# A change to a kernel

A Trainium2 kernel in raw Bass. Each change is traced through the code before it is run; then its result is given, and at the end why.

## The inputs

From the reference program:

~~~python
D_MODEL = 1024
BATCH = 1
SEQ = 1024
DEPTH = 1
N_MEM = 256
Q_BLOCK = 128
RMS_EPS = 1e-6
NEG_INF = -1e30
ROPE_THETA = 10000.0
POS_OFFSET_MAX = 1024
DIFF_HEADS = 8
DIFF_HALF_DIM = 32
DIFF_V_DIM = 2 * DIFF_HALF_DIM
DIFF_QK_WIDTH = DIFF_HEADS * 2 * DIFF_HALF_DIM
DIFF_WIDTH = DIFF_HEADS * DIFF_V_DIM
MLA_HEADS = 8
MLA_Q_RANK = 256
MLA_KV_RANK = 128
MLA_NOPE_DIM = 64
MLA_ROPE_DIM = 32
MLA_QK_DIM = MLA_NOPE_DIM + MLA_ROPE_DIM
MLA_V_DIM = 64
MLA_WIDTH = MLA_HEADS * MLA_V_DIM
MIX_WIDTH = DIFF_WIDTH + MLA_WIDTH
IN_SPLITS = (DIFF_QK_WIDTH,
             2 * DIFF_QK_WIDTH,
             2 * DIFF_QK_WIDTH + DIFF_WIDTH,
             2 * DIFF_QK_WIDTH + DIFF_WIDTH + MLA_Q_RANK,
             2 * DIFF_QK_WIDTH + DIFF_WIDTH + MLA_Q_RANK + MLA_KV_RANK)
IN_PROJ_WIDTH = IN_SPLITS[-1] + MLA_ROPE_DIM
MEM_HEADS = 4
MEM_HEAD_DIM = 128
MEM_WIDTH = MEM_HEADS * MEM_HEAD_DIM
N_GROUPS = 4
EXPERTS_PER_GROUP = 8
N_EXPERTS = N_GROUPS * EXPERTS_PER_GROUP
def setup_inputs(seed=0):
    out = dict(first_inputs(seed))
    for name, value in second_inputs(seed + 1).items():
        if name != "x":
            out[name + "_2"] = value
    return out
def setup_inputs(seed=0):
    import zlib
    import numpy as np
    out = dict(_drawn_inputs(seed))
    spreads = {}
    factors = {'diff_lambda_k2': 7.369,
     'norm_cross_g': 5.804,
     'norm_mem_g': 4.333,
     'b_group_router': 11.488,
     'b_expert_router': 3.342,
     'fox_q_gain_2': 7.179,
     'fox_k_gain_2': 8.0,
     'mlstm_i_bias_2': 200.0,
     'mlstm_h_gain_2': 4.057,
     'swa_q_gain_2': 8.0,
     'swa_k_gain_2': 8.0,
     'swa_sinks_2': 200.0,
     'rel_bias_2': 3.206}
    for name, (base, spread) in spreads.items():
        noise = np.random.default_rng([zlib.crc32(name.encode()), seed]).standard_normal(out[name].shape)
        drawn = base * np.exp(spread * noise) if base else spread * noise
        out[name] = jnp.asarray(drawn.astype(out[name].dtype))
    for name, factor in factors.items():
        out[name] = (out[name] * factor).astype(out[name].dtype)
    return out
~~~

## The kernel

This version passes the check below. Parts that the changes do not touch are left out, as marked.

~~~python
from contextlib import ExitStack
import numpy as np
import concourse.bass as bass
from concourse import mybir
F32 = mybir.dt.float32
F32R = mybir.dt.float32r
I32 = mybir.dt.int32
U32 = mybir.dt.uint32
ALU = mybir.AluOpType
ACT = mybir.ActivationFunctionType
AX = mybir.AxisListType.X
P = 128
S = 1024
D = 1024
ST = S // P
KD = D // P
HALF = 512
EPS = 1e-6
NEG = -1e30
DIFF_HEADS, DIFF_HALF, DIFF_V = 8, 32, 64
DIFF_QK = DIFF_HEADS * 2 * DIFF_HALF
DIFF_W = DIFF_HEADS * DIFF_V
MLA_HEADS, MLA_QR, MLA_KVR, NOPE, ROPE, MLA_V = 8, 256, 128, 64, 32, 64
MLA_QK = NOPE + ROPE
# ... lines 25 to 29 left out
MEM_T, MEM_HEADS, MEM_HD = 256, 4, 128
# ... lines 31 to 41 left out
HD = 64
# ... lines 43 to 78 left out
class Core:
    def __init__(self, nc, ctx, dram, out, scratch):
        self.nc, self.ctx, self.dram, self.out = nc, ctx, dram, out
# ... lines 82 to 84 left out
        self.banks = [[ctx.enter_context(nc.semaphore(f"bank{n}_{i}")) for i in range(SEMS)] for n in range(2)]
        self.bank, self.taken = 0, 0
# ... lines 87 to 130 left out
        self.ident = sb("ident", [P, P])
# ... lines 132 to 145 left out
    def ps(self, name, shape, ctx):
        return ctx.enter_context(self.nc.psum_tensor(self.unused(name), shape, F32))
    def phase(self):
        self.bank, self.taken = 1 - self.bank, 0
# ... lines 150 to 206 left out
    steps(0, per_round, before=False, own=True)
# ... lines 208 to 211 left out
def norm_turn(k, phase, X, tiles, gain, HT, rows_out=None, rows_gain=None, save=None):
    nc = k.nc
    pairs = tiles // 2
    with k.phase() as ctx:
        junk = [k.sb(f"{phase}_junk{b}", [P, D], ctx=ctx) for b in range(2)]
        scaled = [k.sb(f"{phase}_scaled{b}", [P, D], ctx=ctx) for b in range(2)]
        turned = [k.ps(f"{phase}_turned{b}", [P, KD, P], ctx) for b in range(2)]
# ... lines 219 to 229 left out
        def _(act):
# ... lines 231 to 240 left out
            def scale_rows(i, b, t):
# ... lines 242 to 244 left out
                nc.scalar.activation(scaled[b][:], row_of(X, t), ACT.Copy,
                                     scale=k.rstd[:, bass.ds(t, 1)]).then_inc(scaled_ready, 1)
# ... lines 247 to 251 left out
        def _(dve):
            dve.sem_inc(stored, 1)
            link = k.own("dve", dve)
            for i in range(pairs):
                if i:
                    dve.wait_ge(odd_squares, i)
                nc.vector.tensor_tensor_reduce(out=junk[1][:], in0=X[:, 2 * i + 1, :], in1=X[:, 2 * i + 1, :],
                                               scale=1.0, scalar=0.0, op0=ALU.mult, op1=ALU.add,
# ... lines 260 to 266 left out
            def apply_gain(i, b, t):
# ... lines 268 to 270 left out
                target = plain[b][:, :, :] if paired else HT[:, :, bass.ds(t * P, P)]
# ... lines 272 to 281 left out
        if paired:
            @block.gpsimd
            def _(pool):
                pool.sem_inc(lows1, 1)
                with pool.Fori(0, pairs) as i:
                    pool.wait_ge(highs, 2 * i + 2)
                    pool.sem_inc(passed, 1)
                    cols = bass.ds((2 * i + 1) * P, P)
# ... lines 290 to 331 left out
def project_rows(k, phase, w, n_chunks, src, kc, dest, scale=1.0, gain=None, tokens=S, low=None, column_scale=None):
    nc = k.nc
    to_dram = not isinstance(dest, tuple)
    with k.phase() as ctx:
# ... lines 336 to 353 left out
        def chunks(engine, body, start=0):
# ... lines 355 to 377 left out
        def _(pe):
# ... lines 379 to 381 left out
            def multiply(j, b, r, sum_last):
                pe.wait_ge(*((split, 2 * j + 2 + 4) if paired else (w_in[b], 16 * r + 16)))
                pe.wait_ge(evacuated, j + 1)
                for c in range(kc):
                    if c == 2 and sum_last:
                        sum_squares(j - 1)
                    for at in range(0, tokens, HALF):
                        to = min(at + HALF, tokens)
# ... lines 390 to 407 left out
        def _(act):
# ... lines 409 to 414 left out
            def leave(j, b, r):
                act.wait_ge(products, j + 1 + 2)
                if gain is not None:
# ... lines 418 to 422 left out
                    nc.scalar.activation(norm[:], norm[:], ACT.Exp, scale=-0.5).then_inc(rooted, 1)
                elif low is not None:
                    act.wait_ge(stored[b], 32 * r + 16)
                    nc.scalar.activation(stage[b][:], acc[b][:, 0:tokens], ACT.Copy,
                                         scale=column_scale[:, bass.ds(j, 1)]).then_inc(highs, 1)
                elif to_dram:
                    act.wait_ge(stored[b], 16 * r + 16)
                    nc.scalar.activation(stage[b][:], acc[b][:, 0:tokens], ACT.Copy, scale=scale).then_inc(evacuated, 1)
                else:
                    nc.scalar.activation(dest[0][:, bass.ds(j, 1), :].rearrange("p a s -> p (a s)"),
                                         acc[b][:, 0:tokens], ACT.Copy, scale=scale).then_inc(evacuated, 1)
# ... lines 434 to 584 left out
        rows = [k.sb(f"{phase}_rows{b}", [P, S], ctx=ctx) for b in range(2)]
        acc = [k.ps(f"{phase}_acc{b}", [P, S], ctx) for b in range(2)]
        turned = [k.ps(f"{phase}_turned{b}", [P, ST, P], ctx) for b in range(2)]
# ... lines 588 to 659 left out
def first_tokens(k, H, vd, row_weights):
    nc = k.nc
    RING = 7
    with k.phase() as ctx:
# ... lines 664 to 674 left out
        turned = [k.ps(f"ft_turned{b}", [P, KD, P], ctx) for b in range(2)]
# ... lines 676 to 695 left out
        def _(sp):
# ... lines 697 to 724 left out
            for name, (row, count) in GAIN_ROWS.items():
                if name in doubled:
                    for half in range(2):
                        sp.dma_start(gain_rows[row:row + 1, half * 64:half * 64 + 64], k.dram[name]).then_inc(gains_in, 16)
# ... lines 729 to 731 left out
        def _(pool):
# ... lines 733 to 738 left out
            for h in range(DIFF_HEADS):
                half = (h % 2) * HD
# ... lines 741 to 751 left out
        def _(pe):
# ... lines 753 to 761 left out
            nc.tensor.transpose(gains_turned[:, 0:first_count], gain_rows[0:first_count, :],
                                k.ident[0:first_count, 0:first_count]).then_inc(gain_turns, 1)
# ... lines 764 to 781 left out
            for t in range(1, ST):
# ... lines 783 to 791 left out
                if t == ST - 2:
                    pe.wait_ge(gains_in, 16 * n_loads)
                    pe.wait_ge(gains_copied, 1)
                    nc.tensor.transpose(gains_turned[:, :], gain_rows[:, :], k.ident[0:N_GAINS, 0:N_GAINS]).then_inc(gain_turns, 1)
        @block.scalar
        def _(act):
# ... lines 798 to 808 left out
            def scale_rows(t):
# ... lines 810 to 812 left out
                nc.scalar.activation(scaled[t % 2][:], k.X[:, t, :], ACT.Copy, scale=k.rstd[:, t:t + 1]).then_inc(scales, 1)
# ... lines 814 to 908 left out
def first_rows(k, H, vm, heads, raw):
    nc = k.nc
    N, N_LATENT, KPE, FIRST_DIFF, HEADS_BEHIND = 12, 3, 3, 4, 5
    scale = MLA_QK ** -0.5
    with k.phase() as ctx:
# ... lines 914 to 923 left out
        cols = k.sb("cols", [P, 4], ctx=ctx)
        latent = [k.X[:, c, :] for c in range(3)]
# ... lines 926 to 931 left out
        turned = [k.X[:, c, :] for c in (3, 5)]
# ... lines 933 to 946 left out
        half = ROPE // 2
# ... lines 948 to 1022 left out
        def _(pe):
# ... lines 1024 to 1038 left out
            def head(h):
# ... lines 1040 to 1046 left out
                for c in range(2):
                    for n in range(2):
                        nc.tensor.matmul(q_ps[:, n * HALF:(n + 1) * HALF], wq[:, c, h, :], latent[c][:, n * HALF:(n + 1) * HALF],
                                         start=(c == 0), stop=(c == 1))
                for n in range(2):
                    last = nc.tensor.matmul(k_ps[n * NOPE:(n + 1) * NOPE, n * HALF:(n + 1) * HALF], wn[:, h, :],
                                            latent[2][:, n * HALF:(n + 1) * HALF], start=True, stop=True)
                last.then_inc(head_products, 1)
            def value_rows(v):
                pe.wait_ge(*left(N + v - 2))
                for n in range(2):
                    t = 2 * v + n
                    last = nc.tensor.matmul(acc[v % 2][:, n * HALF:(n + 1) * HALF], latent[2][:, t * P:(t + 1) * P],
# ... lines 1060 to 1091 left out
        def _(act):
# ... lines 1093 to 1098 left out
            def leave(j):
                act.wait_ge(products, j + 1)
                if j < N_LATENT:
                    nc.scalar.activation(latent[j], acc[j % 2][:], ACT.Copy)
# ... lines 1103 to 1105 left out
                elif j >= FIRST_DIFF:
# ... lines 1107 to 1110 left out
                    nc.scalar.activation(stage[j % 2][:], acc[j % 2][:], ACT.Copy, scale=k.q_scale[:, m:m + 1]).then_inc(stage_highs, 1)
            def leave_head(h):
# ... lines 1113 to 1122 left out
                nc.scalar.activation(qs[b][0:NOPE, :], q_ps[0:NOPE, :], ACT.Copy, scale=scale).then_inc(nopes, 1)
# ... lines 1124 to 1127 left out
            for j in range(N):
# ... lines 1129 to 1136 left out
                if j == 2:
# ... lines 1138 to 1140 left out
                    nc.scalar.activation(norm, norm, ACT.Exp, scale=-0.5).then_inc(rooted, 1)
            leave_head(MLA_HEADS - 1)
        @block.vector
        def _(dve):
# ... lines 1145 to 1151 left out
            def angles():
                angle = k.rot
                dve.wait_ge(cols_turned, 1)
                link(v.tensor_copy(cols[:], q_ps[:, 0:4]))
                link(v.tensor_scalar(angle[:], angle[:], cols[:, 0:1], None, ALU.mult))
                link(v.tensor_scalar(turns, angle[:], 1.0 / (2 * np.pi), cols[:, 1:2], ALU.mult, ALU.add))
# ... lines 1158 to 1162 left out
                for piece in (c1, c2, c3):
                    link(v.scalar_tensor_tensor(out=angle[:], in0=turns, scalar=-piece, in1=angle[:], op0=ALU.mult, op1=ALU.add))
                link(v.tensor_scalar(angle[:], angle[:], cols[:, 2:3], 3.1415925, ALU.add, ALU.min))
                v.tensor_scalar(angle[:], angle[:], -3.1415925, None, ALU.max).then_inc(angle_made, 1)
            def scale_angles():
                dve.wait_ge(angle_made, 2)
                link(v.tensor_scalar(k.rot[:], k.rot[:], cols[:, 3:4], None, ALU.mult))
# ... lines 1170 to 1173 left out
            def latent_norm():
                dve.wait_ge(sums, 1)
                for n, (ps, width) in enumerate(((q_ps, MLA_QR), (k_ps, MLA_KVR))):
                    v.tensor_scalar(norm[:, n, :], ps[:], 1.0 / width, EPS, ALU.mult, ALU.add).then_inc(meaned, 1)
                dve.wait_ge(rooted, 2)
                gains = (k.gain("mla_q_norm_g", 0, 1), k.gain("mla_q_norm_g", 1, 1), k.gain("mla_kv_norm_g"))
                for c in range(3):
                    v.scalar_tensor_tensor(out=latent[c], in0=latent[c], scalar=gains[c], in1=norm[:, c // 2, :],
# ... lines 1182 to 1205 left out
            def value_rows(u):
                dve.wait_ge(vm_products, u + 1)
                for n in range(2):
                    v.tensor_copy(vm[:, 2 * u + n, :], acc[u % 2][:, n * HALF:(n + 1) * HALF]).then_inc(values, 1)
# ... lines 1210 to 1212 left out
            for n in range(2):
                v.tensor_tensor_reduce(out=lam_junk[:, n, :], in0=lams[:, 2 * n, :], in1=lams[:, 2 * n + 1, :],
                                       scale=1.0, scalar=0.0, op0=ALU.mult, op1=ALU.add,
# ... lines 1216 to 1256 left out
def twin_attention(k, heads, vd, vm, mix, spare):
    nc = k.nc
    N, MAPS, SLOTS_SB = DIFF_HEADS * ST, 3, 9
    ORDER = (0, 7, 1, 6, 2, 5, 3, 4)
    PER_PAIR = 6
    with k.phase() as ctx:
        dq, dk, lq, lk, load = heads
        first_map = [k.sb(f"twin_first{n}", [P, S], ctx=ctx) for n in range(MAPS)]
        second_map = [k.sb(f"twin_second{n}", [P, S], ctx=ctx) for n in range(2)]
        latent_map = [k.sb(f"twin_latent{n}", [P, S], ctx=ctx) for n in range(2)]
        turned_sb = [*(spare[n // 2][:, n % 2 * 4:n % 2 * 4 + 4, :] for n in range(4)),
                     *(k.sb(f"twin_pt{n}", [P, 4, P], ctx=ctx)[:, :, :] for n in range(4, SLOTS_SB))]
        out_sb = k.sb("twin_out_cols", [P, S], ctx=ctx)
        least = k.sb("twin_least", [P, 8, 3], ctx=ctx)
# ... lines 1271 to 1277 stand in the diff
            "twin", "products shifted diff_exps latent_exps weighed mixed turns copied values out_copied row_turns inverted scaled first_highs first_lows latent_highs latent_lows")
        block = ctx.enter_context(nc.Block())
        def tile_of(kind, n):
            return ORDER[n % ST] if kind == "diff" else ST - 1 - ORDER[n % ST]
        pieces, first_piece, last_piece = [], {}, {}
        for n in range(N):
            for kind in ("latent", "diff"):
                chunks = tile_of(kind, n) + 1
                first_piece[kind, n] = len(pieces)
# ... lines 1287 to 1300 stand in the diff
        bank_user_before = {item: order_of_turns[i - 2] for i, item in enumerate(order_of_turns) if i >= 2}
        def freed(item):
            kind, p = bank_user_before[item]
            return (scaled, p + 1) if kind == "rows" else (copied, p + 1)
        def slot_freed(p):
            pair, place = divmod(p - SLOTS_SB, PER_PAIR)
# ... lines 1307 to 1312 stand in the diff
            return 3 * n + m
        @block.sync
        def _(sp):
            load(sp, 1)
            for h in range(2, DIFF_HEADS):
                sp.wait_ge(products, score_of((h - 2) * ST + ST - 1, 2) + 1)
                load(sp, h)
        @block.gpsimd
        def _(pool):
            for h in range(1, DIFF_HEADS):
# ... lines 1323 to 1329 left out
        @block.tensor
        def _(pe):
            def score(n, m):
                h, b = n // ST, n // ST % 2
                kind, rows = ("diff", 3 * DIFF_HALF) if m < 2 else ("latent", MLA_QK)
                parts = ((dq[b][m], dk[b][m]),) if m < 2 else ((lq[b][0], lk[b][0]), (lq[b][0], lk[b][1]), (lq[b][1], lk[b][0]))
                t, s = tile_of(kind, n), score_of(n, m)
# ... lines 1337 to 1348 stand in the diff
                source = first_map[n % MAPS] if kind == "diff" else latent_map[n % 2]
                pe.wait_ge(mixed if kind == "diff" else latent_exps, n + 1)
                for p in pieces_of(kind, n):
                    _, _, start, end = pieces[p]
                    if ("piece", p) in bank_user_before:
                        pe.wait_ge(*freed(("piece", p)))
                    for c in range(start, end):
                        last = nc.tensor.transpose(turned[bank_of["piece", p]][:, c - start, :], source[:, c * P:(c + 1) * P], k.ident[:])
                    last.then_inc(turns, 1)
# ... lines 1358 to 1380 stand in the diff
                    score(n, 0)
                if 4 <= n <= N + 3:
# ... lines 1383 to 1392 stand in the diff
                    turn_probs("latent", n - 1)
        @block.vector
        def _(dve):
            def shift(n, m):
                kind = "diff" if m < 2 else "latent"
                w, s = width(kind, n), score_of(n, m)
                dve.wait_ge(products, s + 1)
                if m == 0:
                    if n >= MAPS:
                        dve.wait_ge(turns, last_piece["diff", n - MAPS] + 1)
                    target, bias, scale = first_map[n % MAPS], k.dist[tile_of(kind, n)][:, 0:w], 2.0 ** -(n // ST + 1)
                elif m == 1:
                    if n >= 2:
                        dve.wait_ge(mixed, n - 1)
                    target, bias, scale = second_map[n % 2], k.dist[tile_of(kind, n)][:, 0:w], 2.0 ** -(n // ST + 1)
                else:
# ... lines 1409 to 1415 stand in the diff
                h, t, st = n // ST, tile_of("diff", n), n % 8
                w = width("diff", n)
                dve.wait_ge(diff_exps, n + 1)
                nc.vector.reciprocal(factor[:, st, 0:1], sums[:, 1, h % 2, t:t + 1]).then_inc(weighed, 1)
                dve.wait_ge(weighed, 2 * n + 1)
                nc.vector.tensor_scalar(factor[:, st, 1:2], sums[:, 0, h % 2, t:t + 1], k.neg_lambda[:, 0:1],
                                        factor[:, st, 0:1], ALU.mult, ALU.mult).then_inc(weighed, 1)
                dve.wait_ge(weighed, 2 * n + 2)
                nc.vector.scalar_tensor_tensor(out=first_map[n % MAPS][:, 0:w], in0=second_map[n % 2][:, 0:w],
                                               scalar=factor[:, st, 1:2], in1=first_map[n % MAPS][:, 0:w],
                                               op0=ALU.mult, op1=ALU.add).then_inc(mixed, 1)
            def scale_rows(h, a):
# ... lines 1428 to 1435 left out
                nc.vector.tensor_tensor(mix[:, tiles, :].rearrange("p t (m n) -> p t m n", m=2)[:, :, :, h * HD:(h + 1) * HD],
                                        turned[bank_of["rows", 2 * h + a]][:, :, :].rearrange("p t (m n) -> p t m n", m=2),
                                        inverse[:, :, tiles].rearrange("p m (t o) -> p t m o", o=1).broadcast_to([P, 4, 2, HD]),
                                        ALU.mult).then_inc(scaled, 1)
            for n, (high, raw) in enumerate((lq[0], lk[0])):
                dve.wait_ge(first_highs, n + 1)
                nc.vector.tensor_tensor(raw[0:MLA_QK, :], raw[0:MLA_QK, :].bitcast(F32), high[0:MLA_QK, :],
                                        ALU.subtract).then_inc(first_lows, 1)
            for n in range(STEPS):
                if n < N:
# ... lines 1446 to 1455 stand in the diff
        def _(act):
            def exponentials(n, m):
                kind = "diff" if m < 2 else "latent"
                w, h = width(kind, n), n // ST
                act.wait_ge(shifted, score_of(n, m) + 1)
                p = (first_map[n % MAPS], second_map[n % 2], latent_map[n % 2])[m][:, 0:w]
                t = tile_of(kind, n)
                last = nc.scalar.activation(p, p, ACT.Exp, scale=-1.0, bias=least[:, n % 8, m:m + 1],
                                            accum_out=sums[:, m, h % 2, t:t + 1])
                if m:
                    last.then_inc(diff_exps if m == 1 else latent_exps, 1)
            def copy_turned(kind, n):
                for p in pieces_of(kind, n):
                    _, _, start, end = pieces[p]
                    act.wait_ge(turns, p + 1)
                    if p >= SLOTS_SB:
# ... lines 1472 to 1482 stand in the diff
            for n in range(STEPS):
                if 2 <= n <= N + 1:
# ... lines 1485 to 1492 stand in the diff
                    exponentials(n, 1)
                    exponentials(n, 2)
def memory_views(W):
    kv, rest = W
    return kv, rest[:, 0:2, :], rest[:, 2:6, :]
def mixed_queries(k, qt, mem_t, W, memory, w, factor, gain):
    nc = k.nc
    x_view = k.dram["x"].rearrange("a (t p) d -> p (a t) d", p=P)
    GROUPS_D = DIFF_HEADS
    with k.phase() as ctx:
# ... lines 1503 to 1508 left out
        rows = [k.sb(f"mix_rows{n}", [P, D], ctx=ctx) for n in range(2)]
# ... lines 1510 to 1547 left out
        def _(pe):
            def turn_in(t):
# ... lines 1550 to 1552 left out
                for c in range(KD):
                    last = nc.tensor.transpose(turned_in[:, c, :], rows[t % 2][:, c * P:(c + 1) * P], k.ident[:])
# ... lines 1555 to 1566 left out
            def turn_out(t):
                pe.wait_ge(scaled_out, t + 1)
                pe.wait_ge(lows_out, t)
                for c in range(KD):
                    last = nc.tensor.transpose(turned_out[:, c, :], scaled[:, c * P:(c + 1) * P], k.ident[:])
# ... lines 1572 to 1581 left out
            def turn_query(t):
                pe.wait_ge(q_steps, 2 * t + 1)
                for h in range(MEM_HEADS):
                    last = nc.tensor.transpose(q_turned[:, h, :], q_rows[:, h * P:(h + 1) * P], k.ident[:])
                last.then_inc(q_turns, 1)
            def turn_memory(t):
# ... lines 1588 to 1591 left out
                for c in range(KD):
                    last = nc.tensor.transpose(turned_in[:, c, :], rows[t][:, c * P:(c + 1) * P], k.ident[:])
# ... lines 1594 to 1611 left out
        def _(act):
            def weight(c):
                act.wait_ge(w_in[c % RING], 16 * (c // RING) + 16)
                nc.scalar.activation(W[0][:, c, :], raw[c % RING], ACT.Copy, scale=row_gain(c)).then_inc(w_highs, 1)
            def query_weight(c):
                act.wait_ge(w_in[c // 2], 48 if c // 2 + RING < KD else 32)
                nc.scalar.activation(Q[0][:, c, :], q_raw(c), ACT.Copy, scale=gain[:, c:c + 1]).then_inc(w_highs, 1)
# ... lines 1619 to 1629 left out
            def latent_scale(t):
# ... lines 1631 to 1633 left out
                nc.scalar.activation(rows[t % 2][:, DIFF_W:], k.X[:, t, DIFF_W:], ACT.Copy,
                                     scale=rstd_in[:, t, GROUPS_D:GROUPS_D + 1]).then_inc(latent_rows, 1)
# ... lines 1636 to 1640 left out
            def norm_out(t):
# ... lines 1642 to 1651 left out
                nc.scalar.activation(scaled[:], k.X[:, t, :], ACT.Copy, scale=k.rstd[:, t:t + 1]).then_inc(scaled_out, 1)
# ... lines 1653 to 1657 left out
            def query_rows(t):
# ... lines 1659 to 1661 left out
                nc.scalar.activation(q_rows[:], q_acc[:], ACT.Copy, scale=MEM_HD ** -0.5).then_inc(q_steps, 1)
# ... lines 1663 to 1667 left out
            def memory_scales():
# ... lines 1669 to 1676 left out
                for t in range(2):
                    nc.scalar.activation(rows[t][:], mem[:, t, :], ACT.Copy, scale=mem_stats[:, 3, t:t + 1]).then_inc(step["scales"], 1)
# ... lines 1679 to 1837 left out
def first_mixer(k):
    with ExitStack() as ctx:
# ... lines 1840 to 1846 left out
        H = pair(k, "mix_h", [P, KD, S], ctx)
# ... lines 1848 to 1853 left out
def memory_tiles(k, qt, mem_t, gained, memory, logits):
# ... lines 1855 to 1857 left out
    with k.phase() as ctx:
# ... lines 1859 to 1873 left out
        scores = k.ps("cross_scores", [P, MEM_HEADS, MEM_T], ctx)
        shared = k.ps("cross_shared", [P, 2 * MEM_HEADS, P], ctx)
        acc = k.ps("cross_acc", [P, D], ctx)
        turned = k.ps("cross_turned", [P, KD, P], ctx)
# ... lines 1878 to 1925 left out
        def _(pe):
# ... lines 1927 to 1940 left out
            def score(t):
                pe.wait_ge(shifted, t)
# ... lines 1943 to 1947 left out
            def turn_probs(t):
                pe.wait_ge(weighed, t + 1)
                pe.wait_ge(head_lows, t)
                if t >= 3:
                    pe.wait_ge(routed_out, t - 2)
                for c in range(2 * MEM_HEADS):
                    last = nc.tensor.transpose(shared[:, c, :], probs[t % 2][:, c // 2, c % 2 * P:(c % 2 + 1) * P], k.ident[:])
                last.then_inc(p_turns, 1)
            def multiply(t):
# ... lines 1957 to 1962 left out
                last.then_inc(values, 1)
# ... lines 1964 to 2006 left out
        def _(act):
# ... lines 2008 to 2014 left out
            def copy_probs(t):
                act.wait_ge(p_turns, t + 1)
                act.wait_ge(values, t)
# ... lines 2018 to 2021 left out
            def head_high(t):
                act.wait_ge(values, t + 1)
                act.wait_ge(products, t)
                nc.scalar.activation(mixed[0][:, :, :], head_cols, ACT.Copy).then_inc(head_highs, 1)
            def exponentials(t):
                act.wait_ge(shifted, t + 1)
                nc.scalar.activation(probs[t % 2][:, :, :], probs[t % 2][:, :, :], ACT.Exp).then_inc(exps, 1)
            def scale_rows(t):
# ... lines 2030 to 2033 left out
                nc.scalar.activation(scaled[t % 2][:], k.X[:, t, :], ACT.Copy, scale=k.rstd[:, t:t + 1]).then_inc(scaled_rows, 1)
# ... lines 2035 to 2056 left out
        def _(dve):
# ... lines 2058 to 2060 left out
            def shift(t):
# ... lines 2062 to 2064 left out
                nc.vector.tensor_reduce(stats[t % 2][:, 0, :], scores[:, :, :], AX, ALU.max).then_inc(maxed, 1)
                dve.wait_ge(maxed, t + 1)
                nc.vector.tensor_tensor(probs[t % 2][:, :, :], scores[:, :, :], across(stats[t % 2][:, 0, :]),
                                        ALU.subtract).then_inc(shifted, 1)
# ... lines 2069 to 2085 left out
            def weigh(t):
                p, st = probs[t % 2], stats[t % 2]
                dve.wait_ge(exps, t + 1)
                nc.vector.tensor_reduce(st[:, 1, :], p[:, :, :], AX, ALU.add).then_inc(summed, 1)
                dve.wait_ge(summed, 2 * t + 1)
                nc.vector.reciprocal(st[:, 2, :], st[:, 1, :]).then_inc(summed, 1)
                dve.wait_ge(summed, 2 * t + 2)
                nc.vector.tensor_tensor(p[:, :, :], p[:, :, :], across(st[:, 2, :]), ALU.mult).then_inc(weighed, 1)
# ... lines 2094 to 2140 left out
def route(k, logits, slots, weights, spare_rows, slot_of_block, rows, raw, first_up, load_main):
    nc = k.nc
    E, G, EG = EXPERTS, GROUPS, PER_GROUP
    with k.phase() as ctx:
# ... lines 2145 to 2156 left out
        both, upto = sb("both", [P, E, ST], F32R), sb("upto", [P, E, ST], F32R)
# ... lines 2158 to 2177 left out
        made, rounded, shifted, exped, hot_made, ranked, blocks_made, tokens_made, lanes_made, tabled = k.sems(
# ... lines 2179 to 2216 left out
        def _(act):
            nc.scalar.activation(ones_r[:], k.ones[:], ACT.Copy).then_inc(rounded, 1)
            act.wait_ge(shifted, 1)
# ... lines 2220 to 2224 left out
            act.wait_ge(shifted, 2)
# ... lines 2226 to 2233 left out
            for t in range(ST):
                nc.scalar.activation(by_choice[1][:, t, :, :], by_choice[0][:, t, :, :], ACT.Copy,
                                     scale=tokens[:, t:t + 1]).then_inc(tokens_made, 1)
        @block.vector
        def _(dve):
# ... lines 2239 to 2242 left out
            v.tensor_tensor(e_sum[:, :, :], of_groups, along(group_max[:], G), ALU.subtract).then_inc(shifted, 1)
# ... lines 2244 to 2251 left out
            for c in range(2):
                link(v.tensor_reduce(best[c][:], own_e[:, :, :], AX, ALU.max))
                if c:
                    v.tensor_tensor(ratio[:], best[1][:], best[0][:], ALU.subtract).then_inc(shifted, 1)
# ... lines 2256 to 2326 left out
def run_experts(k, slot_of_block, spare_rows, rows, raw, raw_down, first_up, load_main, slots, ahead):
    nc = k.nc
    N = len(SEQUENCE)
    with k.phase() as ctx:
# ... lines 2331 to 2338 left out
        turned = k.ps("moe_turned", [P, KD, BLK], ctx)
# ... lines 2340 to 2459 left out
        def _(act):
# ... lines 2461 to 2468 left out
            def store(i):
# ... lines 2470 to 2472 left out
                cols = slice(0, D if i + 1 < N else HALF)
                nc.scalar.activation(y[i % 2][:, cols], down[:, cols], ACT.Copy).then_inc(y_ready, 1)
                act.wait_ge(y_ready, i + 1)
                kept = stored[i % 2] if i + 2 < N else k.last_expert_rows_out
                act.dma_start(y_out[SEQUENCE[i]][:, cols], y[i % 2][:, cols]).then_inc(kept, 16)
# ... lines 2478 to 2518 left out
        def _(dve):
# ... lines 2520 to 2535 left out
            def weigh(i):
                dve.wait_ge(silus, i + 1)
                if i:
                    dve.wait_ge(h_turns, i)
                nc.vector.tensor_tensor(hidden[:, :, :], up[i % 2][:, 1, :].rearrange("p (q c) -> p c q", c=2),
                                        silu[i % 2][:, :, :], ALU.mult).then_inc(hiddens, 1)
# ... lines 2542 to 2598 left out
    for col, at, n in ((C_FV, 0, 256), (C_SV, 256, 128), (C_MV, 384, 256)):
# ... lines 2600 to 2609 left out
def mixer_rows(k, HT, vm, biases, sinks, spare, raw, first_lower):
# ... lines 2611 to 2619 left out
    N = len(chunks)
# ... lines 2621 to 2625 left out
    with k.phase() as ctx:
# ... lines 2627 to 2631 left out
        bias = k.sb("pr_bias", [H, 3], ctx=ctx)
        index = k.sb("wb_index", [B, 1], ctx=ctx)
# ... lines 2634 to 2636 left out
        rows = k.sb("wb_rows", [8, W2], ctx=ctx)
# ... lines 2638 to 2646 left out
        cols = k.ps("pr_cols", [P, 2, ST, H], ctx)
# ... lines 2648 to 2672 left out
        def _(sp):
# ... lines 2674 to 2727 left out
            for n, name in enumerate(("fox_f_bias_2", "mlstm_i_bias_2", "mlstm_f_bias_2")):
                sp.dma_start(bias[:, n:n + 1], k.dram[name].rearrange("l h -> h l")).then_inc(bias_in, 16)
# ... lines 2730 to 2760 left out
        def _(pool):
# ... lines 2762 to 2765 left out
            nc.gpsimd.iota(index[:], [[0, 1]], 0, 1, allow_small_or_imprecise_dtypes=True).then_inc(wb_made, 1)
# ... lines 2767 to 2770 left out
            for at, to, value in runs:
                nc.gpsimd.memset(bucket[:, at:to], float(value)).then_inc(bucketed, 1)
# ... lines 2773 to 2836 left out
        def _(act):
# ... lines 2838 to 2857 left out
            def roots(j):
# ... lines 2859 to 2862 left out
                nc.scalar.activation(norm[:], norm[:], ACT.Exp, scale=-0.5).then_inc(rooted, 1)
            def soften(n, step):
# ... lines 2865 to 2868 left out
                elif step == 1:
                    act.wait_ge(logged, 3 * n + 1)
                    nc.scalar.activation(logs[n], logs[n], ACT.Exp, scale=-1.0).then_inc(logged, 1)
                else:
                    act.wait_ge(logged, 3 * n + 2)
                    nc.scalar.activation(logs[n], logs[n], ACT.Ln, bias=1.0).then_inc(logged, 1)
# ... lines 2875 to 2889 left out
        def _(dve):
# ... lines 2891 to 2906 left out
            def gate_step(step):
                if step == 0:
                    dve.wait_ge(bias_in, 48)
                    dve.wait_ge(copied, 3)
                    for n in (0, 2):
                        v.tensor_scalar(raws[n], raws[n], bias[:, n:n + 1], None, ALU.add).then_inc(absed, 1)
# ... lines 2913 to 2936 left out
            def window_step(step):
                if step == 0:
                    dve.wait_ge(bucketed, len(runs))
                    dve.wait_ge(wb_made, 4)
                    v.tensor_scalar(hot[:], bucket[:], index[:], None, ALU.is_equal).then_inc(hot_made, 1)
# ... lines 2942 to 3004 left out
def swiglu_up(k, hidden, HT, w_next, early, up_first, ready):
    nc = k.nc
    RING, BANKS, LEAD, PART = 8, 8, 6, KD // 2
    GATE1, UPSUM, GATE2, SUM2, SUM4, SUM3, UP2 = range(7)
    with k.phase() as ctx:
# ... lines 3010 to 3015 left out
        bank = [k.ps(f"up_bank{n}", [P, HALF], ctx) for n in range(BANKS)]
# ... lines 3017 to 3278 left out
def gated_attention(k, HT, v2, vm, biases, sinks, fox_y, ml_y, swa_y, first_gates, lower):
    nc = k.nc
    HEADS, N = 4, SLOTS
# ... lines 3282 to 3284 left out
    with k.phase() as ctx:
# ... lines 3286 to 3305 left out
        scores = k.ps("ga_scores", [P, S], ctx)
        turned = k.ps("ga_turned", [P, ST, P], ctx)
# ... lines 3308 to 3326 left out
        w, at = [], 0
        for t in range(ST):
            width = S - t * P
# ... lines 3330 to 3432 left out
        def _(sp):
            def load_head(g):
# ... lines 3435 to 3439 left out
                if g == 12:
                    sp.wait_ge(values, 8 * ST)
# ... lines 3442 to 3460 left out
            def load_branch(c):
                sp.wait_ge(values, 8 * ST)
# ... lines 3463 to 3465 left out
            def load_row(h):
                if h == 0:
                    sp.wait_ge(shifted, 4 * ST)
                elif h == 1:
                    sp.wait_ge(values, 4 * ST)
# ... lines 3471 to 3520 left out
            def load_conv(c):
                if c == 0:
                    sp.wait_ge(values, 8 * ST)
# ... lines 3524 to 3587 left out
        def _(pe):
            def score(n):
                g, t = n // ST, n % ST
                pe.wait_ge(*head_target(g))
                if n:
                    pe.wait_ge(shifted, n)
                width, key = (S - t * P, t * P) if kind_of(n) == "lstm" else (chunks_of(n) * P, first(n) * P)
                own, other, other_low, own_again = own_of(g), other_of(g), other_low_of(g), own_again_of(g)
                for at in range(0, width, HALF):
                    to = min(at + HALF, width)
# ... lines 3598 to 3602 left out
            def turn_probs(n):
                pe.wait_ge(exps, n + 1)
                pe.wait_ge(copied, turned_count(n))
                if n == 8 * ST:
                    pe.wait_ge(scaled, 8)
                for c in range(chunks_of(n)):
                    last = nc.tensor.transpose(turned[:, c, :], probs[n % 2][:, c * P:(c + 1) * P], k.ident[:])
                last.then_inc(turns, 1)
            def multiply(n):
# ... lines 3612 to 3619 left out
                last.then_inc(values, 1)
            def add_up(n):
                g, t = n // ST, n % ST
                pe.wait_ge(shifted, n + 1)
# ... lines 3624 to 3629 left out
                last.then_inc(values, 1)
# ... lines 3631 to 3674 left out
        def _(act):
# ... lines 3676 to 3699 left out
            def copy_turned(n):
                act.wait_ge(turns, turned_count(n) + 1)
                act.wait_ge(values, n)
                nc.scalar.activation(pt[:, 0:chunks_of(n), :], turned[:, 0:chunks_of(n), :], ACT.Copy).then_inc(copied, 1)
            def exponentials(n):
                g, t = n // ST, n % ST
                act.wait_ge(shifted, n + 1)
# ... lines 3707 to 3709 left out
            def sink_exponentials(g):
                act.wait_ge(shifted, (g + 1) * ST)
                nc.scalar.activation(sink_exp[:, g % 2, :], least[:, g % 2, :], ACT.Exp, bias=sinks[:, g - 8:g - 7]).then_inc(sunk, 1)
            def decay_from(n):
                g, t = n // ST, n % ST
                act.wait_ge(masked, n - 4 * ST + 1)
                bias = k.a_col[:, t, g - 4:g - 3]
# ... lines 3717 to 3725 left out
            def root(h):
# ... lines 3727 to 3729 left out
                nc.scalar.activation(norm[:], norm[:], ACT.Exp, scale=-0.5).then_inc(rooted, 1)
# ... lines 3731 to 3763 left out
        def _(dve):
# ... lines 3765 to 3775 left out
            def leave(q):
# ... lines 3777 to 3779 left out
                t, bank, own = tile_for(m, i), gate_ps[q % 2], stage[m % 2]
# ... lines 3781 to 3792 left out
                nc.vector.tensor_tensor(stage[t][:], prior[:], bank[:], ALU.add).then_inc(added, 1)
                if i == S3_T3:
                    nc.vector.tensor_tensor(stage[2][:], stage[2][:], bank[:], ALU.add).then_inc(added, 1)
            def shift(n):
                g, t = n // ST, n % ST
                width = chunks_of(n) * P
                dve.wait_ge(products, n + 1)
                if n >= 2:
                    dve.wait_ge(turns, turned_count(n - 2) + (kind_of(n - 2) != "lstm"))
                    dve.wait_ge(shifted, n - 1)
                if kind_of(n) == "fox":
                    bias, bound = causal[:, S - width:S], 3e38
                else:
                    bias, bound = biases[:, g - 8, 2 * P - width:2 * P], neg_sinks[:, g - 8:g - 7]
                    if t == 0 and g >= 10:
                        dve.wait_ge(sunk, g - 9)
                nc.vector.tensor_tensor_reduce(out=probs[n % 2][:, 0:width], in0=scores[:, 0:width], in1=bias, scale=-1.0,
                                               scalar=bound, op0=ALU.add, op1=ALU.min,
                                               accum_out=least[:, g % 2, t:t + 1]).then_inc(shifted, 1)
# ... lines 3812 to 3819 left out
            def weigh(n):
                g, t = n // ST, n % ST
                dve.wait_ge(products, n + 1)
                dve.wait_ge(exps, n + 1)
                dve.wait_ge(values, g * ST)
                width = S - t * P
                nc.vector.scalar_tensor_tensor(out=w[t], in0=scores[:, 0:width], scalar=HD ** -0.5, in1=probs[n % 2][:, 0:width],
                                               op0=ALU.mult, op1=ALU.mult).then_inc(shifted, 1)
# ... lines 3828 to 3865 left out
            def normalise(h):
                dve.wait_ge(rooted, 2 * h + 2)
                target = rows_b[:, :, h * HD:(h + 1) * HD]
                nc.vector.tensor_tensor(target, target, norm[:].rearrange("p (t o) -> p t o", o=1).broadcast_to([P, ST, HD]),
                                        ALU.mult).then_inc(normed, 1)
            def gain_rows(i):
# ... lines 3872 to 3874 left out
                target = ml_y[:, c, q * HALF:(q + 1) * HALF]
# ... lines 3876 to 3925 left out
def merge_branches(k, branches, merged, HT, w_next, next_raw, first_raw):
    nc = k.nc
    RING, NB = 6, len(branches)
    with k.phase() as ctx:
# ... lines 3930 to 3935 left out
        out_ps = [k.ps(f"mb_out{b}", [P, S], ctx) for b in range(4)]
# ... lines 3937 to 4054 left out
        rows = [(first_rows[c], spare[3][:, 2 * c + 1, :]) for c in range(2)]
        grown_rows, plain = spare[0][:, 0, :], spare[0][:, 1, :].rearrange("p (c s) -> p c s", s=P)
        scaled = [spare[1][:, b, :] for b in range(2)]
        turned = [k.ps(f"mt_turned{b}", [P, KD, P], ctx) for b in range(2)]
# ... lines 4059 to 4290 left out
        turned = k.ps("mr_turned", [P, KD, P], ctx)
# ... lines 4292 to 4462 left out
def second_mixer(k, slots, weights, HT, up_first, ahead):
    nc = k.nc
    w_in = k.dram["w_in_2"][0]
    H = 4
# ... lines 4467 to 4514 left out
def project_down(k, w, hidden_rows, saved, out, spare, early, kept, ready):
# ... lines 4516 to 4524 left out
    N = 7 * C
    with k.phase() as ctx:
# ... lines 4527 to 4652 left out
        def _(dve):
# ... lines 4654 to 4658 left out
            def add_blocks(n, c):
                to, a, b = {S1_T1: (B12, B12, B11), S2_T2: (B12, B22, B12), S3_T3: (B11, B12, B11), A22_T4: (B12, B12, B21)}[n]
# ... lines 4661 to 4728 left out
def program(nc, dram, out):
    with ExitStack() as ctx:
# ... lines 4731 to 4746 left out
        H = pair(k, "second_h", [P, KD, S], None)
# ... lines 4748 to 4765 left out
~~~

## The check

Each version is built for the chip and then run in the instruction-level simulator with its race detector on. The run must end, and the outputs must be finite and agree with the reference within bounds. A version can fail by a data race, a semaphore race, a deadlock, NaN or inf, wrong values, a read of memory that it has not written, or a refusal by the build. The simulator fills memory that was never written with NaN and refuses most reads of bytes that still belong to an earlier tile.

## Change 1, to the kernel above

~~~diff
--- before.py
+++ after.py
@@ -1271,7 +1271,7 @@
         factor = k.sb("twin_factor", [P, 8, 2], ctx=ctx)
         sums = k.sb("twin_sums", [P, 3, 2, ST], ctx=ctx)
         inverse = k.sb("twin_inverse", [P, 2, ST], ctx=ctx)
-        scores = [k.ps(f"twin_scores{n}", [P, S], ctx) for n in range(2)]
+        score_banks = k.ps("twin_scores", [P, 4 * HALF], ctx)
         turned = [k.ps(f"twin_turned{n}", [P, 4, P], ctx) for n in range(2)]
         out_ps = k.ps("twin_out", [P, S], ctx)
         products, shifted, diff_exps, latent_exps, weighed, mixed, turns, copied, values, out_copied, row_turns, inverted, scaled, first_highs, first_lows, latent_highs, latent_lows = k.sems(
@@ -1287,14 +1287,16 @@
                 for c in range(0, chunks, 4):
                     pieces.append((kind, n, c, min(c + 4, chunks)))
                 last_piece[kind, n] = len(pieces) - 1
-        STEPS = N + 6
-        row_step = {8 * (h + 1) + 4 + a: (h, a) for h in range(DIFF_HEADS) for a in range(2)}
+        STEPS = N + 7
+        row_step = {8 * (h + 1) + 4 + 2 * a: (h, a) for h in range(DIFF_HEADS) for a in range(2)}
+        def cols_of(t):
+            return slice(ORDER.index(t) * P, ORDER.index(t) * P + P)
         order_of_turns = []
         for n in range(STEPS):
+            if 2 <= n <= N + 1:
+                order_of_turns += [("piece", p) for p in range(first_piece["diff", n - 2], last_piece["diff", n - 2] + 1)]
             if n in row_step:
                 order_of_turns.append(("rows", 2 * row_step[n][0] + row_step[n][1]))
-            if 2 <= n <= N + 1:
-                order_of_turns += [("piece", p) for p in range(first_piece["diff", n - 2], last_piece["diff", n - 2] + 1)]
             if 1 <= n <= N:
                 order_of_turns += [("piece", p) for p in range(first_piece["latent", n - 1], last_piece["latent", n - 1] + 1)]
         bank_of = {item: i % 2 for i, item in enumerate(order_of_turns)}
@@ -1307,6 +1309,11 @@
             return 2 * pair + (1 if place in (0, 4) else 2)
         def width(kind, n):
             return (tile_of(kind, n) + 1) * P
+        def scores_of(n, m):
+            at = ((1, 0, 2), (0, 2, 0))[n % 2][m] * HALF
+            return score_banks[:, at:at + width("diff" if m < 2 else "latent", n)]
+        def score_before(n, m):
+            return score_of(n, m) - (((3, 2, 4), (2, 2, 2))[n % 2][m])
         def pieces_of(kind, n):
             return range(first_piece[kind, n], last_piece[kind, n] + 1)
         def score_of(n, m):
@@ -1337,12 +1344,12 @@
                 pe.wait_ge(k.heads_in[b], 16 * TWIN_LOADS * (h // 2 + 1))
                 if m == 2:
                     pe.wait_ge(*((latent_lows, 2 * h) if h else (first_lows, 2)))
-                if s >= 2:
-                    pe.wait_ge(shifted, s - 1)
+                if score_before(n, m) >= 0:
+                    pe.wait_ge(shifted, score_before(n, m) + 1)
                 for i, (q, keys) in enumerate(parts):
                     for at in range(0, width(kind, n), HALF):
                         to = min(at + HALF, width(kind, n))
-                        last = nc.tensor.matmul(scores[s % 2][:, at:to], q[0:rows, t * P:(t + 1) * P],
+                        last = nc.tensor.matmul(scores_of(n, m)[:, at:to], q[0:rows, t * P:(t + 1) * P],
                                                 keys[0:rows, at:to], start=(i == 0), stop=(i == len(parts) - 1))
                 last.then_inc(products, 1)
             def turn_probs(kind, n):
@@ -1358,23 +1365,22 @@
             def multiply(r, half):
                 h, n = r // 4, 2 * r
                 a, b = ORDER[n % ST], ORDER[n % ST + 1]
-                if half == 0 and r % 4 == 0 and h:
-                    pe.wait_ge(out_copied, h)
+                if half == 0 and r % 2 == 0 and h:
+                    pe.wait_ge(out_copied, 2 * h - 1 + r % 4 // 2)
                 pe.wait_ge(copied, last_piece["diff", n + 1] + 1)
                 terms = [(b, c) for c in range(4)] if half == 0 else [(b, c) for c in range(4, b + 1)] + [(a, c) for c in range(a + 1)]
                 for t, c in terms:
                     for m, (kind, V) in enumerate((("diff", vd), ("latent", vm))):
                         own = n if (kind == "diff") == (t == a) else n + 1
                         p = first_piece[kind, own] + c // 4
-                        last = nc.tensor.matmul(out_ps[m * HD:(m + 1) * HD, t * P:(t + 1) * P], V[:, c, h * HD:(h + 1) * HD],
+                        last = nc.tensor.matmul(out_ps[m * HD:(m + 1) * HD, cols_of(t)], V[:, c, h * HD:(h + 1) * HD],
                                                 turned_sb[p % SLOTS_SB][:, c % 4, :], start=(c == 0), stop=(c == t))
                 last.then_inc(values, 1)
             def turn_rows(h, a):
-                pe.wait_ge(out_copied, h + 1)
+                pe.wait_ge(out_copied, 2 * h + 2)
                 pe.wait_ge(*freed(("rows", 2 * h + a)))
                 for t in range(4):
-                    at = (4 * a + t) * P
-                    last = nc.tensor.transpose(turned[bank_of["rows", 2 * h + a]][:, t, :], out_sb[:, at:at + P], k.ident[:])
+                    last = nc.tensor.transpose(turned[bank_of["rows", 2 * h + a]][:, t, :], out_sb[:, cols_of(4 * a + t)], k.ident[:])
                 last.then_inc(row_turns, 1)
             for n in range(STEPS):
                 if n < N:
@@ -1383,10 +1389,10 @@
                     multiply((n - 4) // 2, n % 2)
                 if n < N:
                     score(n, 1)
+                if 2 <= n <= N + 1:
+                    turn_probs("diff", n - 2)
                 if n in row_step:
                     turn_rows(*row_step[n])
-                if 2 <= n <= N + 1:
-                    turn_probs("diff", n - 2)
                 if n < N:
                     score(n, 2)
                 if 1 <= n <= N:
@@ -1409,7 +1415,7 @@
                     if n >= 2:
                         dve.wait_ge(turns, last_piece["latent", n - 2] + 1)
                     target, bias, scale = latent_map[n % 2], k.causal[:, S - w:S], -1.0
-                nc.vector.tensor_tensor_reduce(out=target[:, 0:w], in0=scores[s % 2][:, 0:w], in1=bias, scale=scale,
+                nc.vector.tensor_tensor_reduce(out=target[:, 0:w], in0=scores_of(n, m), in1=bias, scale=scale,
                                                scalar=3e38, op0=ALU.add, op1=ALU.min,
                                                accum_out=least[:, n % 8, m:m + 1]).then_inc(shifted, 1)
             def weigh(n):
@@ -1446,10 +1452,10 @@
                     shift(n, 0)
                 if n < N:
                     shift(n, 1)
+                if 1 <= n <= N:
+                    weigh(n - 1)
                 if n in row_step:
                     scale_rows(*row_step[n])
-                if 1 <= n <= N:
-                    weigh(n - 1)
                 if n < N:
                     shift(n, 2)
         @block.scalar
@@ -1472,11 +1478,12 @@
                         act.wait_ge(values, slot_freed(p))
                     nc.scalar.activation(turned_sb[p % SLOTS_SB][:, 0:end - start, :], turned[bank_of["piece", p]][:, 0:end - start, :],
                                          ACT.Copy).then_inc(copied, 1)
-            def copy_out(h):
-                act.wait_ge(values, 8 * (h + 1))
+            def copy_out(h, bank):
+                act.wait_ge(values, 8 * h + 4 * bank + 4)
                 if h:
                     act.wait_ge(row_turns, 2 * h)
-                nc.scalar.activation(out_sb[:], out_ps[:], ACT.Copy).then_inc(out_copied, 1)
+                cols = slice(bank * HALF, (bank + 1) * HALF)
+                nc.scalar.activation(out_sb[:, cols], out_ps[:, cols], ACT.Copy).then_inc(out_copied, 1)
             act.wait_ge(k.heads_in[0], 16 * TWIN_LOADS)
             for high, raw in (lq[0], lk[0]):
                 nc.scalar.activation(high[0:MLA_QK, :], raw[0:MLA_QK, :].bitcast(F32), ACT.Copy).then_inc(first_highs, 1)
@@ -1485,8 +1492,8 @@
                     copy_turned("diff", n - 2)
                 if n < N:
                     exponentials(n, 0)
-                if n % ST == 3 and n > ST:
-                    copy_out(n // ST - 1)
+                if n % ST in (0, 3) and n >= ST:
+                    copy_out(n // ST - 1, n % ST // 3)
                 if 1 <= n <= N:
                     copy_turned("latent", n - 1)
                 if n < N:
~~~

### Trace

1. The diff, hunk by hunk.
 - PSUM: two `twin_scores` tensors [P, S] become one `score_banks` [P, 2048].
 - `STEPS` goes from N + 6 to N + 7 with N = 64. `row_step` spreads the row turns to steps 8h+12 and 8h+14. `cols_of` is new. `order_of_turns` puts diff pieces ahead of rows.
 - `scores_of` and `score_before` are new.
 - `score` waits on `shifted` through `score_before` and writes `scores_of`.
 - `multiply` has a new `out_copied` wait and new `out_ps` columns. `turn_rows` waits `2 * h + 2` and reads `cols_of`.
 - PE order: `turn_probs("diff")` now precedes `turn_rows`.
 - `shift` reads `scores_of`. DVE order: `weigh` now precedes `scale_rows`.
 - `copy_out` copies one bank at a time, at steps n % 8 in (0, 3).

2. PSUM space. `score_banks` takes 2048 × 4 = 8192 bytes, which is 4 banks. `turned` takes 2 and `out_ps` takes 2, making 8, as before. Every score matmul starts on a multiple of 512 columns and writes at most 512, so each stays within one bank.

3. Do widths fit the places? For even n the diff tiles are 0, 1, 2, 3 (at most 512 columns) and the latent tiles 7, 6, 5, 4 (640 to 1024). For odd n this is swapped. Even n: m0 in bank 1, m1 in bank 0, m2 in banks 2-3. Odd n: m0 in banks 0-1, m1 in banks 2-3, m2 in bank 0. Narrow scores get one bank and wide ones two, with no overlap inside a step except odd m0 against m2.

4. Does each wait name the true previous user? By s = 3n + m: s0 {1}, s1 {0}, s2 {2,3}, s3 {0,1}, s4 {2,3}, s5 {0}, s6 {1}, s7 {0}, s8 {2,3}, s9 {0,1}.
 - s3 waits for shift 1. DVE shifts increment `shifted` in score order, so `shifted` ≥ 2 covers s0 as well.
 - s4 waits for 2, s5 for 3, s6 for 3, s7 for 5, s8 for 4, s9 for 7 (which covers 6).
 - For n = 0 the results are -3, -1, -2, and no wait is made; these banks are fresh in this phase.
 All match. A shift reading its bank meets PE only in other banks, so no bank conflict appears.

5. Accumulation bits in the scores. A latent score opens each of its banks with i == 0 and continues with i = 1, 2; no other group is issued to those banks meanwhile. The Trainium skill says a start clears bits for the whole bank in the written quadrants, and here nothing else is open.

6. `out_ps` accumulation. Formerly tiles a (below 4) and b (4 or above) lay in separate banks; now `cols_of` puts both in one. Does a start wipe an open group? Half 0 issues b for c = 0..3; half 1 issues b for c = 4..b, then a for c = 0..a. Group b is closed before a starts at c == 0, and clearing takes bits only, not data. Pair r + 1 begins after a is closed. The groups for m = 0 and m = 1 write partitions 0-63 and 64-127, different quadrants. Closed by the order of `terms`.

7. `out_ps` reuse. Pairs r % 4 = 0, 1 use order places 0..3, bank 0; r % 4 = 2, 3 use bank 1. `values` reaches 2r + half + 1: after r = 1 half 1 it is 4, after r = 3 half 1 it is 8. `copy_out(0, 0)` waits 4 and `copy_out(0, 1)` waits 8, correct. For h = 1: r = 4 waits `out_copied` 2·1 - 1 = 1 (bank 0 copied), and r = 6 waits 2. Odd r lies behind the same bank's gate. For h = 7 the waits are 13 and 14, matching `copy_out(6, 0)` and `copy_out(6, 1)`. While ACT reads one bank, PE may write only the other.

8. `out_sb` reuse. `turn_rows(h, a)` reads columns from both halves, and `out_copied` ≥ 2h + 2 covers both copies. `copy_out(h, bank)` overwrites after `row_turns` ≥ 2h, which means both turns of head h - 1. Tile 4a + t is read at the place where `multiply` put it, so `mix` receives the same tiles.

9. Banks of `turned`. PE order in a step is diff n-2, rows, latent n-1, and the list is built in that order. At step 12: the latent 10 pieces came in step 11, then diff 10 (one piece), rows, latent 11 (one piece). Rows waits for the last latent 10 piece, copied at ACT step 11. Latent 11 waits for diff 10, copied at the start of ACT step 12. At step 13 the first diff 11 piece waits for `scaled` from DVE step 12. Piece numbers still run latent 0, diff 0, latent 1, diff 1, the order in which ACT counts `copied`.

10. Deadlock between the reordered streams? PE step 12 diff 10 waits `mixed` 11, made by `weigh(10)` at DVE step 11. DVE step 12: `weigh(11)` needs `diff_exps` 12, from ACT step 11; `scale_rows` then needs the row turn, which needs only `out_copied` 2 from ACT step 11. ACT step 11's `copy_out(0, 1)` needs `values` 8 from PE step 11's `multiply(3, 1)`, which needs diff 7 copied at ACT step 9. `shift(n, 1)` needs `weigh(n-2)`, one DVE step earlier. Each edge goes to an earlier step or earlier in the same one.

11. Later copies. ACT step 16 `copy_out(1, 0)` needs `row_turns` 2 from PE step 14 and `values` 12 from PE step 15. PE step 12 `multiply(4, 0)` needs `out_copied` 1 from ACT step 8. No cycle.

12. Tail. Copies of head 7 fall at steps 64 and 67, with `values` 60 and 64; 64 comes from `multiply(31, 1)` at PE step 67. Row turns fall at 68 and 70, and `STEPS` = 71 includes 70. Rows (7,0) and (7,1) wait for the two diff 63 pieces, copied at step 65.

13. `sums` for `scale_rows` of head h, whose last call is now at step 8h+14: head h + 2 writes the same half from step 8h+16, behind that step's shift on DVE. The head of `scale_rows` is left out, but its place on DVE stays ahead of that shift.

14. `slot_freed` depends on the order of `terms` and on piece numbers, neither changed. For latent 2q, the first piece needs `values` 2q - 2 from PE step 2q + 1, issued in that step ahead of its turn.

15. Weighing. No fault was found. The riskiest new access is a score matmul into a bank shared by scores of differing width, closed by `pe.wait_ge(shifted, score_before(n, m) + 1)`; next is the shared bank of a and b, closed by the order of `terms`. The forecast is that the version should pass.

Verdict before the run: it passes the check (chance of passing: 90 in 100).

### Result

The version passed the check. It also gave the right result on a Trainium2 chip.

## Why change 1 passed

A near version failed with a data race:

~~~text
PsumBankConflict: PSUM bank conflict (core 0): PE WRITE(twin_out) and the earlier Activation READ(twin_out) both use PSUM bank 7, partitions 0-31, and nothing orders them: the earlier instruction is Activation instruction #165 and engine PE is only synchronized with Activation instructions through #162.
Prior Instruction I-5786 : ACT Activation wait:S[bank1_8]>=6 out=[dt.float32@twin_out_cols_set+640:[[1024, 128], [1, 384]]] in=[dt.float32@twin_out_set+640:[[1024, 128], [1, 384]], 0, 1, 0] func=ActivationFunctionType.Copy  update:S[bank1_9]++1
[cut]
~~~

From that version to this one (the hunks that bear on the fault; one other is left out):

~~~diff
--- before.py
+++ after.py
@@ -1290,5 +1290,6 @@
         STEPS = N + 7
         row_step = {8 * (h + 1) + 4 + 2 * a: (h, a) for h in range(DIFF_HEADS) for a in range(2)}
-        early_out, late_out = slice(5 * P, S), slice(0, 5 * P)
+        def cols_of(t):
+            return slice(ORDER.index(t) * P, ORDER.index(t) * P + P)
         order_of_turns = []
         for n in range(STEPS):
@@ -1365,6 +1366,6 @@
                 h, n = r // 4, 2 * r
                 a, b = ORDER[n % ST], ORDER[n % ST + 1]
-                if r % 4 == 0 and h:
-                    pe.wait_ge(out_copied, 2 * h - 1 + half)
+                if half == 0 and r % 2 == 0 and h:
+                    pe.wait_ge(out_copied, 2 * h - 1 + r % 4 // 2)
                 pe.wait_ge(copied, last_piece["diff", n + 1] + 1)
                 terms = [(b, c) for c in range(4)] if half == 0 else [(b, c) for c in range(4, b + 1)] + [(a, c) for c in range(a + 1)]
@@ -1373,5 +1374,5 @@
                         own = n if (kind == "diff") == (t == a) else n + 1
                         p = first_piece[kind, own] + c // 4
-                        last = nc.tensor.matmul(out_ps[m * HD:(m + 1) * HD, t * P:(t + 1) * P], V[:, c, h * HD:(h + 1) * HD],
+                        last = nc.tensor.matmul(out_ps[m * HD:(m + 1) * HD, cols_of(t)], V[:, c, h * HD:(h + 1) * HD],
                                                 turned_sb[p % SLOTS_SB][:, c % 4, :], start=(c == 0), stop=(c == t))
                 last.then_inc(values, 1)
@@ -1479,8 +1479,9 @@
                     nc.scalar.activation(turned_sb[p % SLOTS_SB][:, 0:end - start, :], turned[bank_of["piece", p]][:, 0:end - start, :],
                                          ACT.Copy).then_inc(copied, 1)
-            def copy_out(h, cols):
-                act.wait_ge(values, 8 * h + (6 if cols == early_out else 8))
+            def copy_out(h, bank):
+                act.wait_ge(values, 8 * h + 4 * bank + 4)
                 if h:
                     act.wait_ge(row_turns, 2 * h)
+                cols = slice(bank * HALF, (bank + 1) * HALF)
                 nc.scalar.activation(out_sb[:, cols], out_ps[:, cols], ACT.Copy).then_inc(out_copied, 1)
             act.wait_ge(k.heads_in[0], 16 * TWIN_LOADS)
@@ -1492,6 +1493,6 @@
                 if n < N:
                     exponentials(n, 0)
-                if n % ST in (2, 3) and n > ST:
-                    copy_out(n // ST - 1, early_out if n % ST == 2 else late_out)
+                if n % ST in (0, 3) and n >= ST:
+                    copy_out(n // ST - 1, n % ST // 3)
                 if 1 <= n <= N:
                     copy_turned("latent", n - 1)
~~~

The likeliest break was `copy_out` reading one bank of `twin_out` while PE is still filling it. The rule is the message's: an Activation read and a PE write in one bank and quadrant must be ordered. The Trainium skill states the same per bank and quadrant.

In the near version tile t sat at `t * P`. The copy named in the message waits `>=6`, the near `copy_out` at h = 0, and reads 384 columns from 640: tiles 5, 6, 7. The next pair, r = 3, writes tile 4 at columns 512 to 639, in the same bank. Its only `out_copied` wait stood under `r % 4 == 0`, so nothing held PE back. The PE instruction is cut off. Half 0 is issued ahead of the turn of diff 8, which ACT awaits before this copy, so r = 3 half 1 (tile 4, c = 4) is the likely partner.

Here `cols_of` puts tiles 0, 7, 1, 6 in the first bank and 2, 5, 3, 4 in the second. `act.wait_ge(values, 8 * h + 4 * bank + 4)` starts each copy only when all four tiles of its bank are summed. `pe.wait_ge(out_copied, 2 * h - 1 + r % 4 // 2)` bars the next head from that bank until its copy ends.

The trace in hindsight. The forecast was right. Step 7 decided it: `values` 4 and 8 let the two copies of head 0 start, `out_copied` 1 and 2 gate r = 4 and r = 6, and 13 and 14 gate the last head. That is the hazard on which the near version failed, although step 15 names the score banks and the order of `terms` and not this one. Step 10 goes too far in saying that the row turn needs only `out_copied` 2: `turn_rows` also waits through `freed` for the last latent 10 piece, which step 9 places in ACT step 11, so its conclusion stands. No other false step was found. Step 13 rests on the left-out head of `scale_rows`, as it says, and step 4's fresh banks at n = 0 rest on phase separation that is not printed. The passing run raises no objection to either under the simulator, and the chip gave the right result.

To carry over. When a PSUM copy is split so that part of it starts earlier, check that every matmul into a bank and quadrant it reads is either finished before the copy or waits for it, even when the columns are disjoint.
